# A change to a kernel

A Trainium2 kernel in Tile. Each change is traced through the code before it is run; then its result is given, and at the end why.

## The inputs

From the reference program:

~~~python
D_MODEL = 1024
BATCH = 1
SEQ = 256
DEPTH = 1
HG_HEADS = 4
HG_HEAD_K = 128
HG_HEAD_V = 128
HG_KEY = HG_HEADS * HG_HEAD_K
HG_VAL = HG_HEADS * HG_HEAD_V
GLA_HEADS = 4
GLA_HEAD_K = 64
GLA_HEAD_V = 128
GLA_KEY = GLA_HEADS * GLA_HEAD_K
GLA_VAL = GLA_HEADS * GLA_HEAD_V
GLA_GATE_RANK = 16
GLA_GATE_NORMALIZER = 16.0
MIX_WIDTH = HG_VAL + GLA_VAL
IN_SPLITS = (HG_KEY, HG_KEY, HG_VAL, HG_VAL, GLA_KEY, GLA_KEY, GLA_VAL, GLA_GATE_RANK, GLA_VAL)
IN_WIDTH = sum(IN_SPLITS)
CHUNK = 64
PEER_HEADS = 8
PEER_N_KEYS = 128
PEER_N_EXPERTS = PEER_N_KEYS * PEER_N_KEYS
PEER_QUERY_DIM = 256
PEER_HALF = PEER_QUERY_DIM // 2
PEER_TOPK = 16
PEER_BLOCK = 128
EPS = 1e-6
N_BRANCH = 4
BRANCH_W = D_MODEL // 2
DN_HEADS = 4
DN_DK = BRANCH_W // DN_HEADS
DN_DV = BRANCH_W // DN_HEADS
DN_CHUNK = 64
CONV_W = 4
GM_GROUPS = 4
GM_CH = BRANCH_W // GM_GROUPS
GM_CHUNK = 128
SW_HEADS = 8
SW_KV_HEADS = 2
SW_HD = BRANCH_W // SW_HEADS
SW_WINDOW = 128
SW_BLOCK = 128
MEM_LEN = 256
def setup_inputs(seed=0):
    out = dict(first_inputs(seed))
    for name, value in second_inputs(seed + 1).items():
        if name != "x":
            out[name + "_2"] = value
    return out
def setup_inputs(seed=0):
    import zlib
    import numpy as np
    out = dict(_drawn_inputs(seed))
    spreads = {}
    factors = {'hg_lower_logits': 4.292,
     'hg_norm_g': 3.03,
     'gla_norm_g': 2.877,
     'norm_mem_2': 6.334,
     'sinks_2': 120.897,
     'dn_norm_2': 4.532,
     'gm_norm_2': 8.0,
     'spatial_b_2': 5.462,
     'norm2_g': 2.878}
    for name, (base, spread) in spreads.items():
        noise = np.random.default_rng([zlib.crc32(name.encode()), seed]).standard_normal(out[name].shape)
        drawn = base * np.exp(spread * noise) if base else spread * noise
        out[name] = __import__('jax').numpy.asarray(drawn.astype(out[name].dtype))
    for name, factor in factors.items():
        out[name] = (out[name] * factor).astype(out[name].dtype)
    return out
~~~

## The kernel

This version passes the check below. Parts that the changes do not touch are left out, as marked.

~~~python
from contextlib import ExitStack
import numpy as np
import concourse.bass as bass
import concourse.tile as tile
from concourse import mybir
from concourse._compat import with_exitstack
F32 = mybir.dt.float32
F32R = mybir.dt.float32r
BF = mybir.dt.bfloat16
I32 = mybir.dt.int32
U32 = mybir.dt.uint32
AF = mybir.ActivationFunctionType
OP = mybir.AluOpType
AX = mybir.AxisListType
PSUM = bass.MemoryType.PSUM
P = 128
T = 256
NB = T // P
D = 1024
# ... lines 20 to 28 stand in the diff
LEVELS = (1, 2, 4, 8, 16, 32, 64)
C_N1, C_NP, C_NM, C_BG, C_HG, C_CW, C_SB = 0, 8, 16, 24, 26, 34, 82
C_END = 86
# ... lines 32 to 41 stand in the diff
    live = list(gens)
    while live:
        for g in list(live):
            try:
                next(g)
            except StopIteration:
                live.remove(g)
def weave(main, fill, rate):
    due, more, i = 0.0, True, 0
    for waits in main:
        if waits is True:
            next(fill)
            yield
            continue
        due += rate(i) if callable(rate) else rate
        i += 1
        while more and due >= 1.0:
            due -= 1.0
            try:
                next(fill)
            except StopIteration:
                more = False
        yield
    yield from fill
def pace(main, step, fills, gap):
    now, wake = 0.0, {f: 0.0 for f in fills}
    def go(f):
        try:
            r = next(f)
# ... lines 71 to 83 left out
def until(d, *keys):
    for _ in range(10000):
        if all(k in d for k in keys):
            return
        yield True
    raise KeyError(keys)
def chain(*gens):
    for g in gens:
        yield from g
@with_exitstack
def kernel_body(ctx, tc, I, out, dbg=None):
    nc = tc.nc
    dbg = dbg or {}
# ... lines 97 to 102 stand in the diff
    def slot(name, dt=F32):
# ... lines 104 to 114 stand in the diff
        return t.rearrange("p (c n) -> p c n", c=2)
    def load_to(n, queue=nc.sync):
        while state["next"] < min(n, 4 * G_END):
            i = state["next"]
            raw[i] = slot(f"w{i}")
            queue.dma_start(out=raw[i], in_=I["wts"][4 * STREAM[i // 4] + i % 4])
            state["next"] += 1
    def cut(x, hi, lo, eng=None):
        S.copy(hi, x)
        (eng or V).tensor_tensor(out=lo, in0=x, in1=hi.bitcast(F32), op=OP.subtract)
# ... lines 125 to 131 stand in the diff
    def wt(g, c):
        i = 4 * g + c // 2
        load_to(i + 1 + state["depth"])
        cut_to(i + 1 + state["ahead"])
        return chunks(raw[i])[:, c % 2]
    def wt2(g, c):
        wt(g, c)
        return [p[:, c % 2] for p in parts[4 * g + c // 2]]
    xv = I["x"].rearrange("o (b p) d -> p (o b) d", p=P)
    xr = [slot(f"x{b}") for b in range(NB)]
    mats = cpool.tile([P, 4, P], F32, name="mats")
    ident, tri, low, up = [mats[:, i] for i in range(4)]
    chan = cpool.tile([P, C_END], F32, name="chan")
    lvl = cpool.tile([P, 7, P], F32, name="lvl")
    w_low = slot("w_low")
    w_glow, w_gup = w_low[:, :KC * 16].rearrange("p (c n) -> p c n", c=KC), w_low[:16, 512:768]
    rows = cpool.tile([P, R_END], F32, name="rows")
    nc.sync.dma_start(out=xr[0], in_=xv[:, 0])
    nc.sync.dma_start(out=mats, in_=I["mats"])
    nc.sync.dma_start(out=xr[1], in_=xv[:, 1])
    nc.sync.dma_start(out=chan, in_=I["chan"])
    load_to(4)
    nc.sync.dma_start(out=w_glow, in_=I["w_glow"].rearrange("p (c n) -> p c n", c=KC))
    nc.sync.dma_start(out=w_gup, in_=I["gla_w_gate_up"][0])
    load_to(6)
    nc.sync.dma_start(out=rows, in_=I["rows"][:, :R_END].to_broadcast([P, R_END]))
    load_to(8)
    nc.sync.dma_start(out=lvl, in_=I["lvl"])
    def row(i, name, queue=S):
        t = slot(name)
        queue.dma_start(out=t, in_=I["gains"][i:i + 1].to_broadcast([P, D]))
# ... lines 163 to 170 left out
    G.iota(iota16, pattern=[[1, 16]], base=0, channel_multiplier=0, allow_small_or_imprecise_dtypes=True)
    def bank(name, tag="pj"):
        return psum.tile([P, 512], F32, tag=tag, name=name)
    def bank4(name, tag="ps"):
        return bank(name, tag).rearrange("p (a b) -> p a b", b=P)
    def small(name, *shape, dt=F32, bufs=2):
        return work.tile([P, *shape], dt, tag=name, name=name, bufs=bufs)
    def rstd(ss, n, scale, name, eps=EPS):
        t = small(f"rsa{n}", n)
        V.tensor_scalar(t, ss, scale, eps, op0=OP.mult, op1=OP.add)
        r = small(f"rsb{n}", n)
        if state["pool"]:
            G.tensor_tensor(out=r, in0=t, in1=mhalf.to_broadcast([P, n]), op=OP.pow)
            return r
        ri, u = r.bitcast(I32), small(f"rsc{n}", n)
        V.tensor_single_scalar(ri, t.bitcast(I32), 1, op=OP.logical_shift_right)
        V.tensor_scalar(ri, ri, -1.0, float(0x5F3759DF), op0=OP.mult, op1=OP.add)
        for _ in range(3):
            V.scalar_tensor_tensor(u, r, -0.5, r, op0=OP.mult, op1=OP.mult)
            V.tensor_tensor(out=u, in0=u, in1=t, op=OP.mult)
            V.scalar_tensor_tensor(r, u, 1.5, r, op0=OP.add, op1=OP.mult)
        return r
    state["pool"] = True
    def row_rstd(x, width, name, junk=None):
        ss = small("ss", 1)
        j = slot(f"{name}_sq") if junk is None else junk
        S.activation(j[:, :width], x, AF.Square, accum_out=ss)
        return rstd(ss, 1, 1.0 / width, name)
    def rstd2(ss):
        t = small("rst2", 2)
        V.tensor_scalar(t[:, 0:1], ss[:, 0:1], ss[:, 1:2], EPS, op0=OP.add, op1=OP.add)
        G.tensor_tensor(out=t[:, 1:2], in0=t[:, 0:1], in1=mhalf, op=OP.pow)
        return t[:, 1:2]
    def halves_rstd(x, junk, adds, meanwhile=lambda: None):
        ss = small("ssh", 2)
        for nh in range(2):
            s = slice(nh * 512, (nh + 1) * 512)
            adds[nh](s)
            S.activation(junk[:, s], x[:, s], AF.Square, scale=D ** -0.5, accum_out=ss[:, nh:nh + 1])
# ... lines 210 to 212 left out
    def transposed(x, put, n=KC, scale=None):
        for h in range(n // 4):
            pt = bank4("pt")
            for c in range(4):
                cc = 4 * h + c
                if scale is None:
                    TE.transpose(pt[:, c], x[:, cc * P:(cc + 1) * P], ident)
                else:
                    TE.matmul(pt[:, c], x[:, cc * P:(cc + 1) * P], scale, start=True, stop=True)
            yield
            put(h, pt)
        yield
    def put_into(dst):
        def put(h, pt):
            o = dst[:, 4 * h:4 * h + 4]
            if h % 2:
                V.tensor_copy(o, pt)
            else:
                S.copy(o, pt)
        return put
    def gained(o, pt, gain, h):
        V.tensor_tensor(out=o, in0=pt, in1=gain[:, 4 * h:4 * h + 4, None].to_broadcast([P, 4, P]), op=OP.mult)
    def mm3(ps, first, second, start, stop):
        (fh, fl), (sh, sl) = first, second
        TE.matmul(ps, fh, sh, start=start, stop=False)
        TE.matmul(ps, fh, sl, start=False, stop=False)
        TE.matmul(ps, fl, sh, start=False, stop=stop)
    def proj_tok(g, xT, name, n=KC, c0=0, w0=0):
        ps = bank(name)
        for c in range(n):
            x = xT(c0 + c)
            if isinstance(x, tuple):
                mm3(ps, x, wt2(g, w0 + c), c == 0, c == n - 1)
            else:
                TE.matmul(ps, x, wt(g, w0 + c), start=c == 0, stop=c == n - 1)
            if c % 2:
                yield
        return ps
    def proj_chan(ps, g, cb, xT):
        s = slice(cb * P, (cb + 1) * P)
        for c in range(KC):
            x = xT(c)
            if isinstance(x, tuple):
                mm3(ps, [w[:, s] for w in wt2(g, c)], x, c == 0, c == KC - 1)
            else:
                TE.matmul(ps, wt(g, c)[:, s], x, start=c == 0, stop=c == KC - 1)
    def scaled(x, name):
        xs = slot(f"{name}_s")
# ... lines 261 to 273 stand in the diff
                for c in range(4):
                    S.activation(t[:, c], pt[:, c], AF.Copy, scale=chan[:, C_N1 + 4 * h + c:C_N1 + 4 * h + c + 1])
            cut(t, xh[h][:, :, tb], xl[h][:, :, tb])
        xs = scaled(xr[b], f"n1{b}")
        yield
        yield from transposed(xs, put)
    def xT_all(c):
        return xh[c // 4][:, c % 4], xl[c // 4][:, c % 4]
    def xT_of(b):
        def f(c):
            return tuple(t[c // 4][:, c % 4, b * P:(b + 1) * P] for t in (xh, xl))
        return f
# ... lines 286 to 288 left out
    gls_ = slot3("gls", 2 * KC, 16, F32R)
    gls = gls_[:, :KC], gls_[:, KC:]
    def bounds():
        V.tensor_tensor(out=lb[:, 0], in0=l0, in1=l1, op=OP.max)
        V.tensor_tensor(out=lb[:, 1], in0=l0, in1=lb[:, 0], op=OP.subtract)
        V.tensor_tensor(out=lb[:, 2], in0=l1, in1=lb[:, 0], op=OP.subtract)
        S.activation(lb[:, 1:3], lb[:, 1:3], AF.Exp)
        V.tensor_tensor(out=lb[:, 3], in0=lb[:, 1], in1=lb[:, 2], op=OP.add)
        V.reciprocal(lb[:, 4], lb[:, 3])
        V.tensor_tensor(out=fb, in0=lb[:, 2], in1=lb[:, 4], op=OP.mult)
        V.tensor_scalar(fb, fb, 0.5, None, op0=OP.mult)
        V.tensor_tensor(out=fa, in0=lb[:, 1], in1=lb[:, 4], op=OP.mult)
        V.tensor_tensor(out=fa, in0=fa, in1=fb, op=OP.add)
        V.tensor_scalar(nfb, fb, -1.0, None, op0=OP.mult)
        cut(w_glow, gls[0], gls[1])
    q1 = [slot3(f"q1{b}", 6) for b in range(NB)]
    k1 = [slot3(f"k1{b}", 6) for b in range(NB)]
    f1 = [slot3(f"f1{b}", 6) for b in range(NB)]
    v1 = [slot3(f"v1{b}", 8) for b in range(NB)]
    og = [slot3(f"og{b}", 8) for b in range(NB)]
    def chan_pair(g, hh, name):
        ps = bank(name)
        for j in range(2):
            proj_chan(ps[:, j * T:(j + 1) * T], g, 2 * hh + j, xT_all)
        return ps
    def by_block(ap, b):
        return ap.rearrange("p (j b t) -> p j b t", j=2, b=NB)[:, :, b]
    def front_chan():
        two = psum.tile([P, 2, 512], F32, tag="acc", bufs=1, name="hf")
        pss = [bank("hf"), bank("hf"), two[:, 0], two[:, 1]]
        for c in range(KC):
            for cb in range(4):
                mm3(pss[cb][:, :T], [w[:, cb * P:(cb + 1) * P] for w in wt2(G_IN, c)], xT_all(c), c == 0, c == KC - 1)
        for h in range(4):
            th = small("th", 512)[:, :T]
            S.activation(th, pss[h][:, :T], AF.Tanh, scale=0.5)
            for b in range(NB):
                t = th[:, b * P:(b + 1) * P]
# ... lines 327 to 333 stand in the diff
        glow = slot("glow")[:16, :T]
        V.tensor_copy(glow, ps[:16, :T])
        for hh in range(2):
            ps = chan_pair(G_IN + 1, hh, "hq")
            th = small("th", 512)
            S.activation(th, ps, AF.Tanh, scale=0.5)
            ph = slot("ph")[:, :512]
            S.activation(ph, ps, AF.Copy, scale=0.5)
            for b in range(NB):
                V.scalar_tensor_tensor(q1[b][:, 2 * hh:2 * hh + 2], by_block(th, b), 1.0, by_block(ph, b),
                                       op0=OP.add, op1=OP.mult)
            if hh == 0:
                pz = bank("gz")
                for j in range(2):
                    TE.matmul(pz[:, j * T:(j + 1) * T], w_gup[:, j * P:(j + 1) * P], glow, start=True, stop=True)
                za, zm = small("th", 512), slot("zm")[:, :512]
                for j in range(2):
                    bg = chan[:, C_BG + j:C_BG + j + 1]
                    s = slice(j * T, (j + 1) * T)
                    S.activation(za[:, s], pz[:, s], AF.Abs, bias=bg)
                    V.tensor_scalar(zm[:, s], pz[:, s], bg, 0.0, op0=OP.add, op1=OP.min)
                S.activation(za, za, AF.Exp, scale=-1.0)
                S.activation(za, za, AF.Ln, bias=one)
                V.tensor_tensor(out=zm, in0=zm, in1=za, op=OP.subtract)
                for b in range(NB):
                    S.activation(f1[b][:, 4:6], by_block(zm, b), AF.Exp, scale=1.0 / 16.0)
            yield
        ps = chan_pair(G_IN + 2, 0, "gq")
        for b in range(NB):
            S.activation(q1[b][:, 4:6], by_block(ps, b), AF.Copy, scale=64.0 ** -0.5)
        yield
        ps = chan_pair(G_IN + 2, 1, "gk")
        for b in range(NB):
            S.copy(k1[b][:, 4:6], by_block(ps, b))
        yield
    def gate_tok(dst, ps, gain):
        th = small("th", 512)
        S.activation(th, ps, AF.Tanh, scale=0.5)
# ... lines 372 to 390 stand in the diff
        return (h, 0, P) if h < 4 else (4 + (h - 4) // 2, 64 * (h % 2), 64 * (h % 2) + 64)
    def halves(t, m):
        v = t.rearrange("p a (n two m) -> p a n two m", two=2, m=m)
        return v[:, :, :, 0], v[:, :, :, 1]
    mx = {}
    def mixer_levels(b, lag):
# ... lines 397 to 400 left out
        fill = G if b == 0 else V
# ... lines 402 to 404 left out
        todo = []
        def scores(level, kt, qt):
            m = LEVELS[level - 1] if level else 0
            for i0, hs in ((0, (0, 1, 2, 3)), (4, (4, 6)), (6, (5, 7))):
# ... lines 409 to 421 left out
                todo.append((level, o, mask, ps))
        def place():
            for level, o, m, ps in todo:
# ... lines 425 to 428 left out
            todo.clear()
        scores(0, k, q)
        yield
        for m in LEVELS:
            sh = [P, 6, P // (2 * m), m]
            (p0, p1), (s0, _) = halves(pfx, m), halves(sfx, m)
# ... lines 435 to 440 left out
            for _ in range(lag):
# ... lines 442 to 447 left out
        if b + 1 < NB:
# ... lines 449 to 453 left out
    def mixer_state(b):
        _, ql, kl = mx[b]
        for g0, g1 in ((0, 4), (4, 6)):
            pt = bank4("kst_p")
            for t in range(g0, g1):
                TE.transpose(pt[:, t - g0], kl[:, t], ident)
# ... lines 460 to 473 left out
    def mixer_out(b):
        sc, ql, _ = mx[b]
        mix = slot("mix")
        ss = small("ss8", 8)
        pos = []
        for g in range(2):
            po = bank4("o1")
            pos.append(po)
# ... lines 482 to 489 left out
        for g, po in enumerate(pos):
            sq = small("th", 512).rearrange("p (a b) -> p a b", a=4)
            S.activation(sq, po, AF.Square)
            V.tensor_reduce(out=ss[:, 4 * g:4 * g + 4], in_=sq, axis=AX.X, op=OP.add)
            if b == 0:
                rs.append(rstd(ss[:, 4 * g:4 * g + 4], 4, 1.0 / P, "on"))
                if g == 0:
                    V.tensor_tensor(out=mixes[g], in0=po, in1=og[b][:, 0:4], op=OP.mult)
# ... lines 498 to 500 left out
        for g, (m, r) in enumerate(zip(mixes, rs)):
            if b or g:
                V.tensor_tensor(out=m, in0=pos[g], in1=og[b][:, 4 * g:4 * g + 4], op=OP.mult)
# ... lines 504 to 507 left out
        def put(h, pt):
            cut(pt, *[t[:, 4 * h:4 * h + 4] for t in mixT])
        yield from transposed(mix, put_into(mixT) if b else put)
        for nh in range(2):
            ps = yield from proj_tok(G_OUT + nh, lambda c: mixT[:, c] if b else tuple(t[:, c] for t in mixT), "wo")
            o = xr[b][:, nh * 512:(nh + 1) * 512]
            V.tensor_tensor(out=o, in0=ps, in1=o, op=OP.add)
            if b == 0:
                if nh == 0:
# ... lines 517 to 523 stand in the diff
    gw = [cpool.tile([P, 8, 16], F32, name=f"gw{b}") for b in range(NB)]
    act = cpool.tile([P, 8, 16], F32, name="act")
    hn, hnT, rowt, score = {}, {}, {}, {}
    def load_keys():
        rowt["n2"] = row(0, "row_n2")
        sk = [slot3(f"skT{i}", 8) for i in range(2)]
        for i in range(2):
            S.dma_start(out=sk[i], in_=I["skT"][:, i * 1024:(i + 1) * 1024].rearrange("p (h n) -> p h n", h=8))
        rowt["sk"] = sk
    def peer_norm(b):
        if b:
            hn[b] = slot(f"hn{b}")
            r = row_rstd(xr[b], D, "n2", hn[b])
            V.scalar_tensor_tensor(hn[b], xr[b], r, rowt["n2"], op0=OP.mult, op1=OP.mult)
        else:
            r = rstd2(score["ss"])
            for s in (slice(0, 512), slice(512, D)):
                V.scalar_tensor_tensor(hn[b][:, s], xr[b][:, s], r, rowt["n2"][:, s], op0=OP.mult, op1=OP.mult)
        hnT[b] = slot3(f"hnT{b}", 8)
        yield
        yield from transposed(hn[b], put_into(hnT[b]))
    def top8(src, vals, idxs, i):
        o = slice(8 * i, 8 * i + 8)
        if i:
            V.match_replace(out=src, in_to_replace=vals[:, 0:8], in_values=src, imm_value=-3.0e38)
        V.max(out=vals[:, o], in_=src)
        V.max_index(idxs[:, o], vals[:, o], src)
    def peer_scores(b, h):
        if b and (b, h // 4) not in score:
            score[b, h // 4] = slot3(f"score{h // 4}", 8)
# ... lines 554 to 560 stand in the diff
        yield
        psc = bank4("psc")
        for j in range(2):
            k = 2 * h + j
            TE.matmul(psc[:, j], qT[:, j], rowt["sk"][k // 8][:, k % 8], start=True, stop=True)
        s = score[b, h // 4][:, 2 * (h % 4):2 * (h % 4) + 2] if b else small("sc2", 2, P)
# ... lines 567 to 569 left out
    def first_scores():
        ps = [bank("pq"), bank("pq")]
        qT = [small("qT", 2, P)[:, j] for j in range(2)]
        for j in range(2):
            proj_chan(ps[j][:, :P], G_Q, j, lambda c: hnT[0][:, c])
        psc = [bank("psc", "ps")[:, :P] for j in range(2)]
# ... lines 576 to 579 left out
    routed = {}
    def peer_select(b, h):
        yield from until(score, (b, "of", h))
        s = score[b, "of", h]
        tv, ti = small("tv", 2, 16), small("ti", 2, 16, dt=U32)
# ... lines 585 to 588 left out
        cand = small("cand", 16, 16, bufs=1)
        best, pos = small("best", 16), small("pos", 16, dt=U32)
        V.tensor_tensor(out=cand, in0=tv[:, 0, :, None].to_broadcast([P, 16, 16]),
                        in1=tv[:, 1, None, :].to_broadcast([P, 16, 16]), op=OP.add)
        flat = cand.rearrange("p a b -> p (a b)")
        tif = small("tif", 2, 16, dt=BF)
        def places(c0, c1):
            n, c = c1 - c0, slice(c0, c1)
            pa = small("pa", 2, 16, dt=U32)[:, :, :n]
            V.tensor_single_scalar(pa[:, 0], pos[:, c], 4, op=OP.logical_shift_right)
            V.tensor_single_scalar(pa[:, 1], pos[:, c], 15, op=OP.bitwise_and)
            paf = small("paf", 2, 16, dt=BF)[:, :, :n]
            V.tensor_copy(paf, pa)
            sel = small("sel", 2, 16)[:, :, :n]
            oh = small("oh", 2, 16, 16, bufs=1, dt=BF)[:, :, :n]
# ... lines 604 to 606 left out
            V.tensor_reduce(out=sel, in_=oh, axis=AX.X, op=OP.add)
            V.scalar_tensor_tensor(idx[b][:, h, c], sel[:, 0], 128.0, sel[:, 1], op0=OP.mult, op1=OP.add)
# ... lines 609 to 615 left out
        nm, es, ex = small("nm", 1), small("es", 1), small("ex", 16)
        S.activation(nm, best[:, 0:1], AF.Copy, scale=-1.0)
        S.activation(ex, best, AF.Exp, bias=nm, accum_out=es)
        places(8 if first else 0, 16)
        routed[b, h] = True
        yield
        V.reciprocal(es, es)
# ... lines 623 to 683 stand in the diff
            V.tensor_tensor(out=x[:, s], in0=x[:, s], in1=a.rearrange("p a n -> p (a n)")[:, s], op=OP.add)
        def scale(s):
            V.scalar_tensor_tensor(x[:, s], x[:, s], r, nf[:, s], op0=OP.mult, op1=OP.mult)
        r = halves_rstd(x, junk, (add, add))
        cut_to(4 * Z_GV + 1, G)
# ... lines 689 to 696 stand in the diff
        hh2[b] = slot3(f"hh{b}", 8, P, F32R), slot3(f"hl{b}", 8, P, F32R)
        def put(h, pt):
# ... lines 699 to 705 stand in the diff
        yield
        V.scalar_tensor_tensor(xr[b], xr[b], r, rowt["nf"], op0=OP.mult, op1=OP.mult)
        dump("x2", xr[b], lambda d: d[b * P:(b + 1) * P])
        yield
    mk, mv = {}, {}
    def memory():
        memT = []
        for b in range(NB):
            t = slot(f"mem{b}")
            S.dma_start(out=t, in_=I["mem"].rearrange("o (b p) d -> p (o b) d", p=P)[:, b])
            memT.append(slot3(f"memT{b}", 8))
            def put(h, pt):
                gained(memT[b][:, 4 * h:4 * h + 4], pt, chan[:, C_NM:C_NM + 8], h)
            ts = scaled(t, f"nm{b}")
            yield
            yield from transposed(ts, put)
        mk[0] = slot3("mk", 4, T)
        for b in range(NB):
            ps = bank("mk")
            for j in range(4):
                proj_chan(ps[:, j * P:(j + 1) * P], G_MEM, j, lambda c: memT[b][:, c])
# ... lines 727 to 729 left out
        for b in range(NB):
            ps = yield from proj_tok(G_MEM + 1, lambda c: memT[b][:, c], "mv")
# ... lines 732 to 735 left out
    def pre2(b):
        hT[b] = slot3(f"hT{b}", 8)
        def put(h, pt):
            s = slice(4 * h, 4 * h + 4)
            gained(hT[b][:, s], pt, chan[:, C_NP:C_NP + 8], h)
        xs = scaled(xr[b], f"np{b}")
        yield
        yield from transposed(xs, put)
    def pre2_cut(b):
        hh2[b] = slot3(f"hh{b}", 8, P, F32R), slot3(f"hl{b}", 8, P, F32R)
        cut(hT[b], *hh2[b])
# ... lines 747 to 751 left out
    def qkv(b):
        qkvT = []
        for g in range(3):
            ps = bank("qkv")
            for cb in range(4):
                proj_chan(ps[:, cb * P:(cb + 1) * P], G_QKV + b * AGAIN + g, cb, h_of(b))
                yield
            yield
            raw_ = slot("qkvr")[:, :4 * (P + 3)].rearrange("p (a b) -> p a b", a=4)
# ... lines 761 to 765 left out
            if b + 1 < NB:
# ... lines 767 to 769 left out
            for cb in range(4):
                cw = chan[:, C_CW + 4 * (4 * g + cb):C_CW + 4 * (4 * g + cb) + 4]
                S.activation(dst[:, cb], raw_[:, cb, 0:P], AF.Copy, scale=cw[:, 0:1])
                for tap in range(1, 4):
                    V.scalar_tensor_tensor(dst[:, cb], raw_[:, cb, tap:tap + P], cw[:, tap:tap + 1],
                                           dst[:, cb], op0=OP.mult, op1=OP.add)
                if cb % 2:
                    yield
            th = small("th", 512).rearrange("p (a b) -> p a b", b=P)
            S.activation(th, dst, AF.Tanh, scale=0.5)
            V.scalar_tensor_tensor(dst, th, 1.0, dst, op0=OP.add, op1=OP.mult)
            qkvT.append(dst)
            yield
        B2["qkvT", b] = qkvT
    def small_proj(b):
        ws = B2["w_small"]
        ps = bank("swk")
        for c in range(KC):
# ... lines 788 to 800 left out
        ps = bank(name)
# ... lines 802 to 826 left out
        V.tensor_tensor(out=z, in0=ba[:, 4:8], in1=rows[:, R_DT:R_DT + 4], op=OP.add)
        V.scalar_tensor_tensor(g, z, -1.0, z, op0=OP.mult, op1=OP.min)
        S.activation(g, g, AF.Exp)
        S.activation(g, g, AF.Ln, bias=one)
# ... lines 831 to 834 left out
        V.scalar_tensor_tensor(g, z, 0.0, g, op0=OP.max, op1=OP.add)
        V.scalar_tensor_tensor(g, g, -1.0, nea, op0=OP.mult, op1=OP.mult)
        V.tensor_scalar(beta, beta, 0.5, 0.5, op0=OP.mult, op1=OP.add)
        yield
        ps = bank4("gc")
# ... lines 840 to 846 left out
        V.tensor_tensor(out=ekd, in0=ps[:, 0, 4:8], in1=gc, op=OP.subtract)
        S.activation(egc, gc, AF.Exp)
        S.activation(ekd, ekd, AF.Exp)
        V.tensor_scalar(hb, beta, 0.5, None, op0=OP.mult)
# ... lines 851 to 856 left out
        S.activation(dL, dL, AF.Exp, scale=-1.0)
        yield
        V.scalar_tensor_tensor(nbe, beta, -1.0, egc, op0=OP.mult, op1=OP.mult)
        V.tensor_tensor(out=dT, in0=dT, in1=tri[:, None, :].to_broadcast([P, 4, P]), op=OP.mult)
        V.tensor_tensor(out=dL, in0=dL, in1=low[:, None, :].to_broadcast([P, 4, P]), op=OP.mult)
        return beta, egc, ekd, nbe, hb, dT, dL
    st = {}
    def deltanet(b):
# ... lines 865 to 867 left out
        X = slot3("X", 8)
# ... lines 869 to 871 left out
        ps = bank4("l2p")
# ... lines 873 to 897 left out
        pq = bank4("kq")
# ... lines 899 to 901 left out
        V.tensor_tensor(out=dT, in0=pq, in1=dT, op=OP.mult)
# ... lines 903 to 912 left out
        V.tensor_tensor(out=X[:, 4:8], in0=idb, in1=Lm, op=OP.subtract)
# ... lines 914 to 922 left out
        for i in range(2, 8):
# ... lines 924 to 934 left out
            lo, hi = [h_[:, 0:4] for h_ in halves(X, LEVELS[i - 1])][0], [h_[:, 4:8] for h_ in halves(X, LEVELS[i - 1])][1]
# ... lines 936 to 982 left out
        V.tensor_reduce(out=ss, in_=o[:, 4:8], axis=AX.X, op=OP.add)
# ... lines 984 to 1006 left out
    def branch_T(n, b, z=None):
# ... lines 1008 to 1010 left out
            V.tensor_tensor(out=y, in0=y, in1=B2[z, "of", b], op=OP.mult)
# ... lines 1012 to 1015 left out
        def put(h, pt):
            cut(pt, *parts_)
        yield from transposed(y, put, n=4)
# ... lines 1019 to 1035 left out
        ps = bank4("sp")
# ... lines 1037 to 1066 left out
        V.tensor_reduce(out=m, in_=sc, axis=AX.X, op=OP.max)
        V.scalar_tensor_tensor(m, m, sc_, sk, op0=OP.mult, op1=OP.max)
        V.tensor_scalar(nm, m, -1.0, None, op0=OP.mult)
        V.tensor_tensor(out=es, in0=sk, in1=m, op=OP.subtract)
# ... lines 1071 to 1076 left out
        V.tensor_tensor(out=su, in0=su, in1=es, op=OP.add)
# ... lines 1078 to 1102 left out
        V.tensor_tensor(out=y.rearrange("p (h d) -> p h d", h=8), in0=po.rearrange("p (h d) -> p h d", h=8),
                        in1=su[:, :, None].to_broadcast([P, 8, 64]), op=OP.mult)
        B2["y", UP_C, b] = y
        yield
    def memory_attn(b):
# ... lines 1108 to 1112 left out
        for hp in range(2):
# ... lines 1114 to 1123 left out
            for j in range(2):
                h = 2 * hp + j
                S.activation(s[:, j], ps[:, j], AF.Exp, scale=sc_, bias=m[:, h:h + 1], accum_out=su[:, h:h + 1])
            yield
            pt = bank4("mt")
            for j in range(4):
                TE.transpose(pt[:, j], s[:, j // 2, (j % 2) * P:(j % 2 + 1) * P], ident)
# ... lines 1131 to 1134 left out
        po = bank4("mo")
# ... lines 1136 to 1140 left out
        y = slot(f"ym{b}")[:, :512]
        V.tensor_tensor(out=y.rearrange("p (h d) -> p h d", h=4), in0=po,
                        in1=su[:, :, None].to_broadcast([P, 4, P]), op=OP.mult)
# ... lines 1144 to 1146 left out
    def gate_proj(n):
        for b in range(NB):
            gates[b, n] = slot(f"gate{b}{n}")
        for nh in range(2):
            for b in range(NB):
                ps = yield from proj_tok(G_GATE + 3 * n + nh, h2_of(b), "gate")
                S.activation(gates[b, n][:, nh * 512:(nh + 1) * 512], ps, AF.Tanh, scale=0.5)
                yield
    mg = {}
    def merge(n):
        order = [(nh, b) for nh in range(2) for b in range(NB)] if n < 3 else [
            (nh, b) for b in range(NB) for nh in range(2)]
        for nh, b in order:
            yield from until(yT, (b, n))
            ps = yield from proj_tok(G_GATE + 3 * n + 2, lambda c: (yT[b, n][0][:, c], yT[b, n][1][:, c]), "up", n=4, w0=4 * nh)
            s = slice(nh * 512, (nh + 1) * 512)
            gt = gates[b, n][:, s]
            if n == 0:
                if nh == 0:
                    mg[b] = slot(f"mg{b}")
                V.scalar_tensor_tensor(mg[b][:, s], gt, 1.0, ps, op0=OP.add, op1=OP.mult)
            else:
                V.scalar_tensor_tensor(gt, gt, 1.0, ps, op0=OP.add, op1=OP.mult)
                V.tensor_tensor(out=mg[b][:, s], in0=mg[b][:, s], in1=gt, op=OP.add)
            yield
    fin = {}
    def finish_T(b):
        fin[b] = slot3(f"mh{b}", 8, P, F32R), slot3(f"ml{b}", 8, P, F32R)
        def put(h, pt):
            hi, lo = [t[:, 4 * h:4 * h + 4] for t in fin[b]]
            S.activation(hi, pt, AF.Copy, scale=0.5)
            V.scalar_tensor_tensor(lo, pt, 0.5, hi.bitcast(F32), op0=OP.mult, op1=OP.subtract)
        yield from transposed(mg[b], put)
    def finish(b):
        mh, ml = fin[b]
        o = slot(f"o{b}")
        ss = small("ssh", 2)
        for nh in range(2):
            ps = yield from proj_tok(G_O2 + nh, lambda c: (mh[:, c], ml[:, c]), "o2")
            S.activation(small("th", 512), ps, AF.Square, scale=D ** -0.5, accum_out=ss[:, nh:nh + 1])
            if nh:
                r = rstd2(ss)
            s = slice(nh * 512, (nh + 1) * 512)
            V.tensor_tensor(out=o[:, s], in0=ps, in1=rowt["np"][:, s], op=OP.mult)
            yield
        for nh in range(2):
            s = slice(nh * 512, (nh + 1) * 512)
            V.scalar_tensor_tensor(o[:, s], o[:, s], r, xr[b][:, s], op0=OP.mult, op1=OP.add)
            nc.sync.dma_start(out=out[0][b * P:(b + 1) * P, s], in_=o[:, s])
        yield
    def both(f, *a, **k):
        for b in range(NB):
            yield from f(*a, b, **k)
    n0, n1 = norm1(0), norm1(1)
    for g, n in ((n0, 0), (n1, 0), (n0, 0), (n1, 1), (n0, 1), (n1, 2), (n0, 3), (n1, 4)):
        next(g, None)
        cut_to(n)
    run(n0, n1)
    bounds()
    state.update(ahead=3, share=3)
    run(front_chan())
# ... lines 1208 to 1235 stand in the diff
    def block2_consts():
        rowt["nf"] = row(1, "row_nf")
        wsm = [slot3(f"wsm{i}", 3, 264) for i in range(3)]
        for c in range(KC):
            S.dma_start(out=wsm[c // 3][:, c % 3], in_=I["w_small"][:, c * 264:(c + 1) * 264])
        B2["w_small"] = wsm
# ... lines 1242 to 1245 left out
        S.dma_start(out=swT, in_=I["swT"].rearrange("p (g t) -> p g t", g=4))
        V.tensor_tensor(out=swT, in0=swT, in1=tri[:, None, :].to_broadcast([P, 4, P]), op=OP.mult)
        B2["swT"] = swT
    def routes():
        for h in range(1, 8):
            if h == 4:
                state["scored"] = True
            yield from peer_scores(0, h)
            yield from peer_select(0, h)
# ... lines 1255 to 1261 stand in the diff
        for h in range(8):
            yield from until(score, (0, "of", h))
            yield from peer_scores(1, h)
        yield from step(block2_consts)
        state["depth"] = 4
        yield from memory()
        yield from until(routed, ("out", 0))
        yield from pre2(0)
        yield from small_proj(0)
        yield from qkv(0)
        yield from q_proj(G_SWQ, "swq", 0)
        yield from q_proj(G_XMQ, "xmq", 0)
        state["depth"] = 0
        yield from deltanet(0)
# ... lines 1276 to 1286 stand in the diff
        return 0.0 if state["left"] <= LAST else 1.0 if i < 14 else 0.3 if i < 75 else 0.5 if i < 500 else 1.0
    run(weave(weave(peer(), routes(), rate_routes), shadow(), rate_shadow))
    state["pool"] = True
    rowt["gm"] = slot("row_gm")[:, :512]
    state["share"] = SHARE
    state["ahead"] = -1
    lo, sp = last_out(1), chain(spatial_u(Z_GU, "gmu", [0]), spatial_u(Z_GV, "gmv", [0]))
    next(lo)
    for _ in range(4):
        next(sp)
    next(lo)
    for _ in range(2):
        next(sp)
    run(lo, sp)
    state.update(depth=4, ahead=3)
    run(spatial_u(Z_GU, "gmu", [1]))
    run(spatial_u(Z_GV, "gmv", [1]))
    def tail_main():
        yield from small_proj(1)
        yield from qkv(1)
        yield from q_proj(G_SWQ, "swq", 1)
        yield from q_proj(G_XMQ, "xmq", 1)
        yield from z_silu(Z_GZ, "zgm")
        yield from z_silu(Z_SW, "zsw")
        yield from z_silu(Z_XM, "zxm")
        yield from z_silu(Z_DN, "zdn", gain=rows[:, R_DN:R_DN + P])
# ... lines 1313 to 1317 left out
        for waits in merge(3):
            yield waits
            i += waits is not True
            if i > 6:
                next(turned, None)
# ... lines 1323 to 1325 left out
        yield from both(branch_T, UP_C, z="zsw")
        yield from memory_attn(1)
        yield from both(branch_T, UP_M, z="zxm")
# ... lines 1329 to 1333 left out
        yield from both(branch_T, UP_A, z="zdn")
    rowt["np"] = row(2, "row_np", nc.sync)
    nc.sync.dma_start(out=rowt["gm"], in_=I["rows"][:, R_GM:R_GM + 512].to_broadcast([P, 512]))
    pace(tail_main(), 1.4, (tail_delta(), tail_spatial(0), tail_spatial(1), tail_rest()), 2.2)
    run(finish(0), finish_T(1))
    run(finish(1))
def pack(inputs):
    a = {k: np.asarray(v) for k, v in inputs.items()}
    f = np.float32
    def tiles(w):
# ... lines 1344 to 1348 left out
    o = np.concatenate([[0], np.cumsum([512, 512, 512, 512, 256, 256, 512, 16, 512])])
    hq, hf, hi, hg, gq, gk, gv, gl, gg = [w[:, o[i]:o[i + 1]] for i in range(9)]
    o = np.concatenate([[0], np.cumsum([1536, 512, 4, 4, 1024, 512, 512, 128, 128, 512, 512, 512, 4096])])
    dq, dz, db, da, guv, gz, sq, sk, sv, sz, xq, xz, gt = [w2[:, o[i]:o[i + 1]] for i in range(13)]
    main = np.concatenate([hf, hq, gq, gk, hi, gv, hg, gg], 1)
    wq = a["peer_w_q"][0]
    sq = sq.reshape(D, 2, 4, 64).transpose(0, 2, 1, 3).reshape(D, 512)
    main2 = np.concatenate([dq, sq, xq, guv, gz, sz, xz, dz], 1)
    up = a["w_up_2"][0]
    wts = [tiles(main), tiles(a["w_out"][0]), tiles(wq), tiles(a["w_mem_kv_2"][0]), tiles(main2)]
    for n in (1, 2, 3, 0):
        wts += [tiles(gt[:, 1024 * n:1024 * (n + 1)]), tiles(up[n])]
    wts += [tiles(a["w_out_2"][0])]
    def kmajor(m):
        k, n = m.shape
        return np.ascontiguousarray(m.reshape(k // P, P, n).transpose(1, 0, 2).reshape(P, -1))
    def cols(v):
        return v.reshape(-1, P).T
    chan = np.concatenate([
# ... lines 1368 to 1371 left out
    rows = np.concatenate([a["hg_norm_g"][0], a["gla_norm_g"][0], a["dn_norm_2"][0], a["a_log_2"][0],
                           a["dt_bias_2"][0], a["sinks_2"][0], a["gm_norm_2"][0]])[None]
    gains = np.stack([a["norm2_g"][0], a["norm_f_g"], a["norm_post_2"][0]])
    i = np.arange(P)
    eye = np.eye(P, dtype=f)
    tri = (i[:, None] <= i[None, :]).astype(f)
    low = (i[:, None] > i[None, :]).astype(f)
    mats = np.stack([eye, tri, low, low.T], 1)
    x = i[:, None] ^ i[None, :]
    lv = [(x >= m) & (x < 2 * m) & (i[:, None] < i[None, :]) for m in LEVELS]
    lvl = np.stack(lv, 1).astype(f)
    skT = a["peer_sub_keys"][0].reshape(16, P, P).transpose(2, 0, 1).reshape(P, 16 * P)
    swT = a["spatial_w_2"][0].transpose(2, 0, 1).reshape(P, 4 * P)
# ... lines 1385 to 1398 stand in the diff
        aps[name] = nc.dram_tensor(f"in_{name}_dram", v.shape, mybir.dt.from_np(v.dtype),
                                   kind="ExternalInput").ap()
    out = nc.dram_tensor("out_0_dram", (1, T, D), F32, kind="ExternalOutput").ap()
    with tile.TileContext(nc) as tc:
        kernel_body(tc, aps, out)
    r = _run(nc, [arrays], core_ids=[0])
    return r.results[0]["out_0_dram"]
~~~

## The check

Each version is built for the chip and then run in the instruction-level simulator with its race detector on. The run must end, and the outputs must be finite and agree with the reference within bounds. A version can fail by a data race, a semaphore race, a deadlock, NaN or inf, wrong values, a read of memory that it has not written, or a refusal by the build. The simulator fills memory that was never written with NaN and refuses most reads of bytes that still belong to an earlier tile. Tile gives a tile its slot at its first write; tiles of one tag take their slots in the order in which the code first writes them, while other ready work may be reordered; a deadlock over slots is found when the kernel is built.

## Change 1, to the kernel above

~~~diff
--- before.py
+++ after.py
@@ -20,9 +20,9 @@
 KC = D // P
 EPS = 1e-6
 NEG = -1.0e30
-AHEAD = 5
-LAG = 12
-N_SLOT = 45
+AHEAD = 3
+LAG = 2
+N_SLOT, N_PAIR = 34, 7
 ZW = 7.0
 SHARE, AH, LAST = 2, 2, 4
 SC_OF = (0, 1, 2, 3, 4, 6, 5, 7)
@@ -32,10 +32,10 @@
 R_HN, R_GN, R_DN, R_AL, R_DT, R_SK = 0, 128, 256, 384, 388, 392
 R_END = R_GM = 400
 M_ID, M_TRI, M_LOW, M_UP = 0, 1, 2, 3
-(G_IN, G_V, G_G, G_OUT, G_Q, G_V2, G_MEM, G_QKV, G_SWQ, G_XMQ, Z_GU, Z_GV, G_AGAIN, Z_GZ, Z_SW, Z_XM, Z_DN, G_GATE,
- G_O2, G_END) = (0, 3, 5, 7, 9, 10, 15, 17, 20, 21, 22, 23, 24, 29, 30, 31, 32, 33, 45, 47)
+(G_IN, G_V, G_G, G_OUT, G_Q, G_MEM, G_QKV, G_SWQ, G_XMQ, Z_GU, Z_GV, G_AGAIN, Z_GZ, Z_SW, Z_XM, Z_DN, G_GATE,
+ G_O2, G_END) = (0, 3, 5, 7, 9, 13, 15, 18, 19, 20, 21, 22, 27, 28, 29, 30, 31, 43, 45)
 AGAIN = G_AGAIN - G_QKV
-STREAM = (*range(10), 3, 4, *range(10, 22), *range(15, 20), *range(22, 40))
+STREAM = (*range(22), *range(15, 20), *range(22, 40))
 SPLIT = ((G_IN, G_Q), (Z_GU, G_AGAIN), (Z_GZ, G_END))
 UP_B, UP_C, UP_M, UP_A = 0, 1, 2, 3
 def run(*gens):
@@ -97,6 +97,7 @@
     V, S, G, TE = nc.vector, nc.scalar, nc.gpsimd, nc.tensor
     cpool = ctx.enter_context(tc.tile_pool(name="consts", bufs=1))
     big = ctx.enter_context(tc.tile_pool(name="big", bufs=N_SLOT))
+    pairs = ctx.enter_context(tc.tile_pool(name="pairs", bufs=N_PAIR))
     work = ctx.enter_context(tc.tile_pool(name="work", bufs=2))
     psum = ctx.enter_context(tc.tile_pool(name="psum", bufs=3, space=PSUM))
     ctx.enter_context(tc.manual_schedule())
@@ -104,11 +105,13 @@
         return big.tile([P, 1024], dt, tag="slot", name=name)
     def slot3(name, n, w=P, dt=F32):
         return slot(name, dt)[:, :n * w].rearrange("p (a b) -> p a b", b=w)
+    def pair(name, dt=F32):
+        return pairs.tile([P, 2048], dt, tag="pair", name=name)
     def dump(name, ap, view):
         if name in dbg:
             nc.sync.dma_start(out=view(dbg[name]), in_=ap)
     raw, parts = {}, {}
-    state = {"next": 0, "cut": 0, "depth": 8, "ahead": 8, "share": 2}
+    state = {"next": 0, "cut": 0, "depth": 8, "ahead": N_PAIR - 2, "share": 2}
     def is_split(i):
         return any(4 * a <= i < 4 * b for a, b in SPLIT)
     def chunks(t):
@@ -125,7 +128,11 @@
     def cut_to(n, eng=None):
         for i in range(state["cut"], min(n, state["next"])):
             if is_split(i):
-                hi, lo = slot(f"wh{i}", F32R), slot(f"wl{i}", F32R)
+                if Z_GV <= i // 4 < G_AGAIN:
+                    hi, lo = slot(f"wh{i}", F32R), slot(f"wl{i}", F32R)
+                else:
+                    wp = pair(f"wp{i}", F32R)
+                    hi, lo = wp[:, :1024], wp[:, 1024:]
                 cut(raw[i], hi, lo, eng or (G if state["pool"] and i % state["share"] == 0 else V))
                 parts[i] = chunks(hi), chunks(lo)
         state["cut"] = max(state["cut"], min(n, state["next"]))
@@ -261,13 +268,13 @@
         r = row_rstd(x, D, name, xs)
         V.tensor_scalar(xs, x, r, None, op0=OP.mult)
         return xs
-    xT = [slot3(f"xT{b}", 8) for b in range(NB)]
     xh = [slot3(f"xh{i}", 4, T, F32R) for i in range(2)]
     xl = [slot3(f"xl{i}", 4, T, F32R) for i in range(2)]
     def norm1(b):
         tb = slice(b * P, (b + 1) * P)
+        xT = slot3(f"xT{b}", 8)
         def put(h, pt):
-            t = xT[b][:, 4 * h:4 * h + 4]
+            t = xT[:, 4 * h:4 * h + 4]
             if b == 0:
                 gained(t, pt, chan[:, C_N1:C_N1 + 8], h)
             else:
@@ -327,7 +334,7 @@
                 V.tensor_scalar(f1[b][:, h], t, fb[:, h:h + 1], fa[:, h:h + 1], op0=OP.mult, op1=OP.add)
                 V.tensor_scalar(k1[b][:, h], t, nfb[:, h:h + 1], fb[:, h:h + 1], op0=OP.mult, op1=OP.add)
         yield
-        state["ahead"] = 8
+        state["ahead"] = N_PAIR - 2
         ps = bank("glow")
         for c in range(KC):
             mm3(ps[:16, :T], [w[:, c] for w in gls], xT_all(c), c == 0, c == KC - 1)
@@ -372,19 +379,23 @@
         V.scalar_tensor_tensor(th, th, 1.0, ps, op0=OP.add, op1=OP.mult)
         V.tensor_tensor(out=dst, in0=th.rearrange("p (h d) -> p h d", h=4),
                         in1=gain[:, None, :].to_broadcast([P, 4, P]), op=OP.mult)
-    def front_v(b):
-        for half in range(2):
-            if b == 0:
-                ps = yield from proj_tok(G_V + half, xT_of(b), "v")
-            else:
-                ps = yield from proj_tok(G_V2 + half, lambda c: xT[b][:, c], "v")
+    def front_both(g, put):
+        ps = [bank("vg") for _ in range(NB)]
+        for c in range(KC):
+            w = wt2(g, c)
+            for b in range(NB):
+                mm3(ps[b], xT_of(b)(c), w, c == 0, c == KC - 1)
+            yield
+        for b in range(NB):
+            put(b, ps[b])
+        yield
+    def front_v(half):
+        def put(b, ps):
             S.copy(v1[b][:, 4 * half:4 * half + 4], ps.rearrange("p (h d) -> p h d", h=4))
-            yield
-    def front_gate(b):
-        for half in range(2):
-            ps = yield from proj_tok(G_G + half, (lambda c: xT[b][:, c]) if b else xT_of(b), "g")
-            gate_tok(og[b][:, 4 * half:4 * half + 4], ps, rows[:, (R_HN, R_GN)[half]:(R_HN, R_GN)[half] + P])
-            yield
+        yield from front_both(G_V + half, put)
+    def front_gate(half):
+        gain = rows[:, (R_HN, R_GN)[half]:(R_HN, R_GN)[half] + P]
+        yield from front_both(G_G + half, lambda b, ps: gate_tok(og[b][:, 4 * half:4 * half + 4], ps, gain))
     s1 = slot3("s1", 8)
     G.memset(s1[:, 4:8], 0.0)
     def head_rows(h):
@@ -517,7 +528,7 @@
                     hn[b], score["ss"] = slot("hn0"), small("ssh", 2)
                 S.activation(hn[b][:, nh * 512:(nh + 1) * 512], o, AF.Square, scale=D ** -0.5,
                              accum_out=score["ss"][:, nh:nh + 1])
-                load_to(4 * G_Q + 6 + 6 * nh)
+                load_to(4 * G_Q + 4 + 2 * nh)
             yield
         dump("h1", xr[b], lambda d: d[b * P:(b + 1) * P])
     idx = [cpool.tile([P, 8, 16], I32, name=f"idx{b}") for b in range(NB)]
@@ -554,7 +565,7 @@
         pq = bank("pq")
         for j in range(2):
             g, cb = divmod(2 * h + j, 4)
-            proj_chan(pq[:, j * P:(j + 1) * P], G_Q + g + 2 * (g > 0), cb, lambda c: hnT[b][:, c])
+            proj_chan(pq[:, j * P:(j + 1) * P], G_Q + g, cb, lambda c: hnT[b][:, c])
             yield
         qT = small("qT", 2, P)
         S.copy(qT, pq[:, :2 * P].rearrange("p (j t) -> p j t", j=2))
@@ -623,61 +634,59 @@
         V.tensor_scalar(gw[b][:, h], ex, es, None, op0=OP.mult)
         routed[b, h, "w"] = True
         yield
-    def gather(table, b, h, s):
-        t = slot(table)
-        G.indirect_dma_start(out=t, out_offset=None, in_=I[table][0],
+    def gather(b, h, s):
+        t = pair("uv")
+        G.indirect_dma_start(out=t, out_offset=None, in_=I["peer_uv"],
                              in_offset=bass.IndirectOffsetOnAxis(ap=idx[b][:, h, s:s + 1], axis=0))
         return t
     acc = {}
     def peer():
         slots = [(b, h, s) for b in range(NB) for h in range(8) for s in range(16)]
-        todo = []
-        for n in range(len(slots) + LAG):
-            if n < len(slots):
-                todo.append(("u", *slots[n]))
-            if n >= LAG:
-                todo.append(("v", *slots[n - LAG]))
-        tiles = {}
-        tiles = {}
-        for i in range(len(todo) + AHEAD):
-            state["left"] = len(todo) + AHEAD - i
-            if i < len(todo):
-                k, b, h, s = todo[i]
-                if k == "u":
-                    yield from until(routed, (b, h))
-                tiles[i] = gather("peer_" + k, b, h, s)
-            if i < AHEAD:
-                continue
-            k, b, h, s = todo[i - AHEAD]
-            t = tiles.pop(i - AHEAD)
-            if k == "u":
+        n = len(slots)
+        tiles, wv = {}, {}
+        for i in range(n + AHEAD + LAG):
+            state["left"] = 2 * (n + AHEAD + LAG - i)
+            if i < n:
+                yield from until(routed, slots[i][:2])
+                tiles[i] = gather(*slots[i])
+            yield
+            j = i - AHEAD
+            if 0 <= j < n:
+                b, h, s = slots[j]
+                t = tiles[j][:, :D]
                 V.scalar_tensor_tensor(t, t, 1.0, hn[b], op0=OP.mult, op1=OP.mult,
                                        accum_out=act[:, h, s:s + 1])
-                if s % 8 == 7:
-                    yield from until(routed, (b, h, "w"))
-                    sl = slice(s - 7, s + 1)
-                    ge = small("ge", 8)
-                    S.activation(ge, act[:, h, sl], AF.Gelu)
-                    V.tensor_tensor(out=gw[b][:, h, sl], in0=gw[b][:, h, sl], in1=ge, op=OP.mult)
-            else:
+                yield from until(routed, (b, h, "w"))
+                ge = small("ge", 1)
+                wv[j] = small("wv", 1, bufs=4)
+                S.activation(ge, act[:, h, s:s + 1], AF.Gelu)
+                S.activation(wv[j], ge, AF.Copy, scale=gw[b][:, h, s:s + 1])
+                if not on_dve(*slots[j]):
+                    dg[j] = small("dg", P, bufs=3)
+                    S.activation(dg[j], ident, AF.Copy, scale=wv[j])
+            j -= LAG
+            if j >= 0:
+                b, h, s = slots[j]
+                t = tiles.pop(j)[:, D:]
                 if h == 0 and s == 0:
                     acc[b] = psum.tile([P, 2, 512], F32, tag="acc", bufs=1, name=f"acc{b}")
-                if b == NB - 1 and h == 7 and s >= 8 and s % 2 == 0:
-                    V.scalar_tensor_tensor(xr[b], t, gw[b][:, h, s:s + 1], xr[b], op0=OP.mult, op1=OP.add)
+                if on_dve(*slots[j]):
+                    V.scalar_tensor_tensor(xr[b], t, wv[j], xr[b], op0=OP.mult, op1=OP.add)
                 else:
-                    dg = small("dg", P, bufs=3)
-                    S.activation(dg, ident, AF.Copy, scale=gw[b][:, h, s:s + 1])
                     for nh in range(2):
-                        TE.matmul(acc[b][:, nh], dg, t[:, nh * 512:(nh + 1) * 512],
+                        TE.matmul(acc[b][:, nh], dg[j], t[:, nh * 512:(nh + 1) * 512],
                                   start=h == 0 and s == 0, stop=h == 7 and s == 15)
                 if b == NB - 1 and h == 7 and 8 <= s < 12:
                     load_to(4 * Z_GU + 2 * (s - 7), S)
-                    if s == 9:
-                        routed["gu"] = True
                 if h == 7 and s == 15 and b + 1 < NB:
                     run(peer_out(b))
                     routed["out", b] = True
-            yield
+                if n <= i < n + 4:
+                    cut_to(4 * Z_GU + 1 + i - n, G if i % 2 else V)
+            yield
+    dg = {}
+    def on_dve(b, h, s):
+        return b == NB - 1 and h == 7 and s >= 8 and s % 2 == 0
     def last_out(b):
         x, junk, a, nf = xr[b], hn[b], acc[b], rowt["nf"]
         def add(s):
@@ -689,8 +698,8 @@
         yield
         r2 = halves_rstd(x, junk, (scale, scale), lambda: cut_to(4 * Z_GV + 2, V))
         dump("x2", x, lambda d: d[b * P:(b + 1) * P])
-        dg = small("dg", P, bufs=3)
-        V.tensor_scalar(dg, ident, r2, None, op0=OP.mult)
+        dr = small("dg", P, bufs=3)
+        V.tensor_scalar(dr, ident, r2, None, op0=OP.mult)
         cut_to(4 * Z_GV + 4, G)
         yield
         hT[b] = slot3(f"hT{b}", 8)
@@ -699,7 +708,7 @@
             s = slice(4 * h, 4 * h + 4)
             gained(hT[b][:, s], pt, chan[:, C_NP:C_NP + 8], h)
             cut(hT[b][:, s], *[t[:, s] for t in hh2[b]])
-        yield from transposed(x, put, scale=dg)
+        yield from transposed(x, put, scale=dr)
     def peer_out(b):
         V.tensor_tensor(out=xr[b], in0=xr[b], in1=acc[b].rearrange("p a n -> p (a n)"), op=OP.add)
         r = row_rstd(xr[b], D, "nf")
@@ -1208,28 +1217,16 @@
     half_gains = rows[:, :R_AL].rearrange("p (a b) -> p a b", b=P)
     V.tensor_scalar(half_gains, half_gains, 0.5, None, op0=OP.mult)
     state.update(depth=7, ahead=3)
-    run(weave(chain(front_v(0), front_gate(0)), mixer_levels(0, 2), 1.0))
+    run(weave(chain(front_v(0), front_v(1), front_gate(0), front_gate(1)), mixer_levels(0, 2), 0.5))
     state["depth"] = 0
     load_to(4 * G_Q + 2)
     load_keys()
-    def front_rest():
-        yield from front_gate(1)
-        yield from front_v(1)
-    rest = front_rest()
-    def after(g, n, k):
-        for h, m in ((g, n), (rest, k)):
-            for _ in range(m):
-                next(h, None)
-    mo, pn = mixer_out(0), peer_norm(0)
-    after(mo, 2, 2)
-    run(mo)
-    load_to(53)
-    after(pn, 1, 2)
-    run(pn)
+    run(mixer_out(0))
+    load_to(4 * G_Q + 8)
+    run(peer_norm(0))
     first_scores()
     run(peer_select(0, 0), mixer_state(0))
-    load_to(54)
-    state["pool"] = False
+    state.update(pool=False, ahead=0)
     def step(f, *a):
         f(*a)
         yield
@@ -1255,7 +1252,6 @@
         for h in range(8):
             yield from peer_select(1, h)
     def shadow():
-        yield from rest
         yield from mixer_levels(1, 1)
         yield from mixer_out(1)
         yield from peer_norm(1)
@@ -1276,11 +1272,6 @@
         yield from sliding(0)
         yield from memory_attn(0)
         pre2_cut(0)
-        yield from until(routed, "gu")
-        yield
-        for i in range(4):
-            cut_to(4 * Z_GU + 1 + i)
-            yield
     def rate_routes(i):
         return 1.0 if i < 11 else 0.31
     def rate_shadow(i):
@@ -1385,14 +1376,14 @@
     r = {
         "x": a["x"], "mats": mats, "chan": chan, "rows": rows, "gains": gains, "lvl": lvl, "wts": np.concatenate(wts),
         "w_glow": kmajor(gl), "gla_w_gate_up": a["gla_w_gate_up"], "skT": skT, "swT": swT,
-        "peer_u": a["peer_u"], "peer_v": a["peer_v"], "mem": a["mem_2"],
+        "peer_uv": np.concatenate([a["peer_u"][0], a["peer_v"][0]], 1), "mem": a["mem_2"],
         "w_small": kmajor(np.concatenate([sk, sv, db, da], 1)),
     }
     return {k: np.ascontiguousarray(v) for k, v in r.items()}
 def kernel(**inputs):
     import concourse.bacc as _bacc
     from concourse.bass_utils import run_bass_kernel_spmd as _run
-    nc = _bacc.Bacc("TRN2", target_bir_lowering=False, num_devices=1)
+    nc = _bacc.Bacc("TRN2", target_bir_lowering=False, num_devices=1, dynamic_dma_scratch_size=4096)
     arrays, aps = {}, {}
     for name, v in pack(inputs).items():
         arrays[f"in_{name}_dram"] = v
~~~

### Trace

1. The diff, in order.
   - Constants: `AHEAD` 3, `LAG` 2, `N_SLOT` 34, `N_PAIR` 7. The group table and `STREAM` are renumbered without G_V2.
   - A new pool "pairs" has tag "pair", 7 tiles of [P, 2048].
   - `state["ahead"]` becomes 5. `cut_to` puts hi/lo into one pair, except for group Z_GV.
   - `xT` moves into `norm1`. Front V and gate are done for both blocks at once, with two "pj" banks.
   - The `mixer_out` preload and the `peer_scores` group index change.
   - `gather` fetches a joint u|v row into a pair. `peer` is rewritten with `dg`, `wv`, `ge`.
   - `dg` becomes `dr` in `last_out`. `rest` and the "gu" wait go.
   - `pack` builds `peer_uv`. The DMA scratch is set to 4096.

2. Group table. There are 19 names and 19 values, ending G_O2 = 43, G_END = 45. `STREAM` has 22 + 5 + 18 = 45 entries. G_Q = 9..12 matches wq at groups 9..12. AGAIN = 22 - 15 = 7, so entries 22..26 repeat 15..19. Z_GZ = 27 maps to 22, G_GATE = 31 to 26, G_O2 = 43 to 38. `G_Q + g` is right without the old offset. Indexing holds.

3. Space. Slots go from 45 x 4 KiB = 180 KiB to 34 x 4 + 7 x 8 = 192 KiB, which is 12 KiB more. The scratch argument falls to 4 KiB against the 16 KiB that the Trainium skill's SBUF page gives for the descriptor scratch, so 12 KiB comes back. The added "wv" tiles are a few bytes. The full total cannot be formed from the printed lines.

4. `peer`, names and writers. `dg` and `on_dve` are bound in `kernel_body` before the generator runs. `until(routed, slots[i][:2])` passes one key, (b, h), which `peer_select` sets; `routed[b, h, "w"]` follows the write of `gw`. `wv[j]` is written by ScalarE before `dg[j]` or the VectorE accumulate reads it. `ge` is one column, and `gw` is no longer changed in place, so the weight is still gw times gelu.

5. `peer`, live tiles. At i = 0..4 gathers and, from i = 3, dots run, and no tile is popped. At i = 5, gather 5 is emitted before tile 0 is popped, so tiles 0..5 make 6 of 7 pairs. A middle trip, i = 100, holds 95..100, again 6. `dg` at i = 5 holds j = 0, 1, 2 and bufs is 3; `wv` has 4. From i = 256, `cut_to(81)` adds a Z_GU pair: after pop 251 there are gathers 252..255 plus one, 5 in all. At i = 259 four Z_GU pairs and tile 255 make 5. The raw tiles exist: `load_to(4 * Z_GU + 2 * (s - 7), S)` reaches 88 at j = 251, which is i = 256. No shortage here.

6. `peer`, numbers. `t = tiles[j][:, :D]` is overwritten by the dot product; the later reads take `[:, D:]`, untouched. `peer_uv` concatenates on axis 1, so row e is u then v, and the index on axis 0 picks it. Matmuls start at h = 0, s = 0 and stop at s = 15, which is odd and so goes to TensorE. Values close.

7. `front_both`. Two "vg" banks accumulate at once in separate banks, so the zero region of `first_mm` (one bank, per the skill's PSUM page) does not clear the other group. Three "pj" buffers let the next call begin once the first put has read its bank. Both blocks use `xT_of(b)`, whose xh/xl come from `norm1`. Fine.

8. Pairs in `front_chan`. `chan_pair(G_IN + 1, ...)` reads parts 4..7 four times. With ahead 5, i = 6 calls `cut_to(12)`: 4..10 hold 7 pairs and part 11 must await part 4. Part 4's last reader is hh = 1, j = 1. Does that reader need ScalarE work queued behind the copy of part 11? The hq bank for hh = 1 reuses glow's, freed by the earlier `V.tensor_copy(glow, ps[:16, :T])`; gz reuses an earlier hf bank. TensorE gets there alone, so this wait ends. The same holds for gq/gk.

9. Pairs in the tail. With `state.update(depth=4, ahead=3)`, `gate_proj` reads one group of four tiles for b = 0 then b = 1. At the fourth tile the cut is three further: 4 + 3 = 7, exactly N_PAIR. `merge` reads tiles 2nh, 2nh+1 over b; its re-read span is at most four tiles, for n = 3. These fit.

10. Pairs in `finish`. The line is `proj_tok(G_O2 + nh, lambda c: (mh[:, c], ml[:, c]), "o2")` for nh = 0, 1, and the operand is a tuple, so `wt2` is used. The indices are 4*43 .. 4*44+3 = 172..179, eight tiles, inside `(Z_GZ, G_END)`, so they are split. `i // 4` is 43 or 44, so the Z_GV exception does not apply and each takes a pair. The code runs `run(finish(0), finish_T(1))` and then `run(finish(1))`. The second call finds `state["cut"]` at 180 and re-reads the same cached `parts[172..179]`. Eight pairs are thus needed over one span, against 7.

11. Can that wait end? Pairs 172..178 fill the pool after all earlier pairs are freed. Part 179's first write needs one of them released. The earliest release is part 172, after `finish(1)` nh = 0, c = 1. `finish(0)` nh = 1, c = 6 reads part 179, and in the code it stands before all of `finish(1)` on TensorE; under `manual_schedule()` that order is kept. The Trainium skill's TensorE page says matmuls start and complete in program order. So TensorE waits for 179, 179 waits for 172, and 172 waits for a later TensorE instruction. Unlike step 8, the releasing reader sits behind the blocked one. Formerly these 16 halves drew on 45 slots.

12. The 34 slots. While `mixer_out(1)` holds the 8 G_OUT raws and Q weights arrive, the count is near the limit. Deciding lines of the mixers are left out, so this stays open.

13. Weighing. Values, names and gather lifetimes hold. The cycle over the eighth G_O2 pair is closed by no printed line, save reordering across TensorE work. The forecast is a deadlock over the "pair" slots, found at the build; slot pressure in step 12 would end the same way.

Verdict before the run: it deadlocks (chance of passing: 22 in 100).

### Result

The version deadlocked.

~~~text
DeadlockException: Deadlock detected!
Tile wp179_9151 (needed by I-9152, InstTensorCopy from kernel.py::126) is waiting for a slot of tag 'pair' of pool 'pairs' (bufs=7); all of that tag's slots are held by wp172_9002, wp173_9016, wp174_9027, wp175_9089, wp176_9107, wp177_9125, wp178_9138.
If the tiles on a line above must be live at the same time, raise bufs= for their tag or give some of them another tag.
  line 1393, in kernel: with tile.TileContext(nc) as tc:
~~~

## Trying a fix

Steps 10 and 11 found it: `wp172` to `wp178` hold all 7 pairs until `finish(1)`, and `wp179` is the eighth. One of the eight G_O2 parts must live outside the pool; two slots for part 179 suffice, leaving both pool sizes alone.

~~~diff
--- before.py
+++ after.py
@@ -129,5 +129,5 @@
         for i in range(state["cut"], min(n, state["next"])):
             if is_split(i):
-                if Z_GV <= i // 4 < G_AGAIN:
+                if Z_GV <= i // 4 < G_AGAIN or i == 4 * G_END - 1:
                     hi, lo = slot(f"wh{i}", F32R), slot(f"wl{i}", F32R)
                 else:
~~~

Part 179 now takes `wh179` and `wl179` from "slot", so parts 172 to 178 fill exactly 7 pairs and no cut waits for `finish(1)`. Pool totals stay as they are. The two slots are asked for late, when the printed tail keeps about 15 of 34 (`xr`, `mg`, `fin`, `o`, `row_np`, raws), with the gates spent. What remains is a race, a scratch limit or a value fault that the build's deadlock hid. Chance of passing: 83 in 100.

The patched version passed the check.

The pass confirms that part 179 in two slots ends the wait, with both pool sizes unchanged; the patched version was not run on a chip. The patch cures the fault and gives up only the pair placement of one part. "must live outside the pool" is too strong: `N_PAIR` 8 with `N_SLOT` 32 takes the same 192 KiB, untested. The forecast's "about 15 of 34" counts printed tiles only and was not measured.

## Why change 1 failed

The deciding rule is arithmetic from the code: the tiles of one tag that must be written before the work that makes the first release can run must fit in the tag's `bufs`. A tile beyond that number may wait if the releasing work does not stand behind it, as in step 8. `parts` caches each pair, and `run(finish(1))` reads the cached ones again, so all eight are live together. The two `finish` calls also stand in the earlier passing kernel, where the 16 halves drew on the "slot" tag with 45 tiles.

On a chip. The build stops while the instructions are being ordered, so no program exists and nothing reaches a chip.

On a chip. The build stops while the instructions are being ordered, so no program exists and nothing reaches a chip.

The trace in hindsight. The forecast was right. Steps 10 and 11 decided it, and both hold.

Step 11 rested on a guess in "under `manual_schedule()` that order is kept": no printed line describes that call, and step 13 rightly left reordering open; the result closes it for this build. Step 12 rested on left-out lines. The patched version passes with `N_SLOT` still 34 while taking two more slots at the end, which settles that doubt for the check. The pass also supports steps 5, 8 and 9, whose pair counts the patch does not touch.

To carry over. When weight tiles move from a large shared tag to a small one of their own, count for each loop how many cached tiles are read again later, up to the last re-read, add those cut ahead, and compare that count with `bufs`. Where it is larger, ask whether the reader that gives the first release can run without the tile that waits. Here a re-read across two calls over two groups needed eight, although a loop over a single group re-reads at most its four tiles.
